# A change to a kernel

A Trainium2 kernel in Tile. Each change is traced through the code before it is run; then its result is given, and at the end why.

## The inputs

From the reference program:

~~~python
D_MODEL = 1024
BATCH = 1
SEQ = 1024
DEPTH = 2
DEC_BATCH = 8
DEC_SEQ = 8
PAST_LEN = 8192
PAGE_SIZE = 128
N_EVEN = (DEPTH + 1) // 2
N_ODD = DEPTH // 2
D_A = D_MODEL
CONV_W = 31
H_B = 8
DK_B = 128
DV_B = 128
D_B = H_B * DV_B
CHUNK_B = 64
D_C = 2 * D_MODEL
H_C = 8
DG_C = D_C // H_C
CHUNK_C = 128
EPS = 1e-6
HK_B = H_B * DK_B
D_IN_AB = 3 * D_A + 2 * HK_B + 2 * D_B
SPLIT_AB = [D_A, 2 * D_A, 3 * D_A, 3 * D_A + HK_B, 3 * D_A + 2 * HK_B, 3 * D_A + 2 * HK_B + D_B]
kernel_name = 'hybrid_conformerconv_hgrn2_gmlp_decode_step'
_first_inputs = setup_inputs
_narrow_inputs = setup_inputs
~~~

The reference program's inputs, by name, type and shape:

~~~text
x_prompt: float32 [1, 1024, 1024]
x_sample: float32 [8, 8, 1024]
state_conv: float32 [1, 8, 30, 1024]
state_hgrn: float32 [1, 8, 8, 128, 128]
norm_ab: float32 [1, 1024]
w_in_ab: float32 [1, 1024, 7168]
conv_w: float32 [1, 31, 1024]
conv_b: float32 [1, 1024]
ln_a_g: float32 [1, 1024]
ln_a_b: float32 [1, 1024]
lb_logits: float32 [2, 1024]
onorm_b: float32 [1, 8, 128]
w_out_ab: float32 [1, 2048, 1024]
norm_c: float32 [1, 1024]
w_in_c: float32 [1, 1024, 6144]
ln_c_g: float32 [1, 2048]
ln_c_b: float32 [1, 2048]
w_s: float32 [1, 8, 128, 128]
b_s: float32 [1, 8, 128]
w_out_c: float32 [1, 2048, 1024]
final_norm: float32 [1024]
~~~

## The kernel

This version passes the check below. Parts that the changes do not touch are left out, as marked.

~~~python
from collections import deque
from contextlib import ExitStack
import concourse.bass as bass
import concourse.tile as tile
from concourse import mybir
from concourse.masks import make_identity
from concourse._compat import with_exitstack
F32 = mybir.dt.float32
F32R = mybir.dt.float32r
I32 = mybir.dt.int32
AF = mybir.ActivationFunctionType
ALU = mybir.AluOpType
P = 128
D = 1024
NPR = 1024
NSB = 8
NSS = 8
NS = NSB * NSS
T = NPR + NS
KD = D // P
PIECES = ((0, 364), (364, 362), (726, 362))
FIRST = ((0, 256), (256, 416), (672, 416))
CW = 31
EPS = 1e-6
NFT = 31
AHEAD = 2
LAG = 1
PACE = 1.06
OUT_GAPS = (2, 3, 2, 4, 3, 3, 3, 3)
# ... lines 30 to 38 left out
):
    nc = tc.nc
    cst = ctx.enter_context(tc.tile_pool(name="cst", bufs=1))
    ftp = ctx.enter_context(tc.tile_pool(name="ftp", bufs=NFT))
    wrp = ctx.enter_context(tc.tile_pool(name="wrp", bufs=2))
    whp = ctx.enter_context(tc.tile_pool(name="whp", bufs=3))
    smp = ctx.enter_context(tc.tile_pool(name="smp", bufs=2))
    mmp = ctx.enter_context(tc.tile_pool(name="mmp", bufs=4, space=bass.MemoryType.PSUM))
    axp = ctx.enter_context(tc.tile_pool(name="axp", bufs=4, space=bass.MemoryType.PSUM))
    def ft(name, dt=F32, shape=(P, T)):
        return ftp.tile(list(shape), dt, tag="ft", name=name)
    def ta(name, shape, dt=F32):
        return smp.tile(list(shape), dt, tag="a", bufs=5, name=name)
    def tb(name, shape, dt=F32):
        return smp.tile(list(shape), dt, tag="b", bufs=10, name=name)
    def th(name, shape, dt=F32):
        return smp.tile(list(shape), dt, tag="h", bufs=6, name=name)
    def ps_mm(name):
        return mmp.tile([P, 512], F32, tag="mm", name=name)
    def ps_ax(name):
        return axp.tile([P, 512], F32, tag="ax", name=name)
    def dscr(name, n, w=T, p=P):
        return [tc.dram_tile([p, w], F32, name=f"{name}{i}") for i in range(n)]
# ... lines 62 to 65 left out
    def counted(f):
        def g(**kw):
            n = 1
            for d_ in kw["out"].shape[1:]:
                n *= d_
            clk["dve"] += 0.13 + n / 960
            return f(**kw)
        return g
# ... lines 74 to 80 left out
    mm = nc.tensor.matmul
# ... lines 82 to 85 left out
    def rows(t):
        return P if t < 8 else NS
    ident = cst.tile([P, P], F32, name="ident")
    make_identity(nc, ident)
    epsc = cst.tile([P, 1], F32, name="epsc")
    nc.vector.memset(epsc, EPS)
    warm = cst.tile([P, 1], F32, name="warm")
# ... lines 93 to 95 left out
    def split(hi, lo, src):
        act(out=hi, in_=src, func=AF.Copy)
        tt_op(out=lo, in0=src, in1=hi.bitcast(F32), op=ALU.subtract)
    def wload(spec):
        kind, w2d, rws, c0 = spec
        shape = {"u": [P, 8, P], "h": [P, 4, 256], "q": [P, 2, 512]}[kind]
        nk, nc_ = shape[1:]
        raw = wrp.tile(shape, F32, tag="wr", name="wr")
        load(out=raw, in_=w2d[rws * P:(rws + nk) * P, c0:c0 + nc_].rearrange("(k p) c -> p k c", p=P))
        return raw, shape
    def wsplit(rw, final=False):
        raw, shape = rw
        if not final:
            hi = whp.tile(shape, F32R, tag="wh", name="wh")
            lo = whp.tile(shape, F32R, tag="wl", name="wl")
        else:
            hi, lo = ft("fwh", F32R, shape), ft("fwl", F32R, shape)
        split(hi, lo, raw)
        return hi, lo
    VAL, GLU, AGT, QC, FC, IC, BGT = (1024 * i for i in range(7))
    wspecs = []
    def plan_u(w2d, c0):
        wspecs.append(("u", w2d, 0, c0))
    def plan_h(w2d, c0, r0=0, n=2):
        for q in range(n):
            wspecs.append(("h", w2d, r0 + 4 * q, c0))
    order0 = [("glu", 0, 0), ("glu", 1, 0), ("val", 0, 1), ("val", 1, 1)]
    for h in range(8):
# ... lines 124 to 154 left out
    def pump():
        if len(wraw) < 2 and wspecs:
            wraw.append((wload(wspecs.popleft()), clk["tick"]))
        if wraw and len(wready) + wuse[0] < 3 and clk["tick"] - wraw[0][1] >= 2:
            wready.append(wsplit(wraw.popleft()[0]))
    def prefetch(n):
        while len(wready) < n and (wraw or wspecs):
            wready.append(wsplit(wraw.popleft()[0] if wraw else wload(wspecs.popleft())))
    def wget(n=1, ahead=None):
        prefetch(n if here["manual"] else n + AHEAD)
        wuse[0] = n
        return [wready.popleft() for _ in range(n)]
    hand = ExitStack()
    hand.enter_context(tc.manual_schedule())
    here = {"manual": True, "exp": 0, "pre": False, "last": False, "kind": "glu"}
    wfirst = []
    gr = tb("gr", [8, P])
# ... lines 172 to 180 left out
    nab = cst.tile([P, 8], F32, name="nab")
# ... lines 182 to 184 left out
    def rsqrt_cols(dst, src, scale):
        tsc(out=dst, in0=src, scalar1=scale, scalar2=EPS, op0=ALU.mult, op1=ALU.add)
        act(out=dst, in_=dst, func=AF.Sqrt)
        nc.vector.reciprocal(out=dst, in_=dst)
    ss0 = cst.tile([P, 9], F32, name="ss0")
# ... lines 190 to 194 left out
    def squares(grp):
        for t in grp:
            n = rows(t)
            sc_ = ss0[0:n, t:t + 1]
            if t % 2 == 1:
                stt(out=junk[0][0:n, 0:D], in0=xt[t][0:n, :], scalar=1.0, in1=xt[t][0:n, :],
                    op0=ALU.mult, op1=ALU.mult, accum_out=sc_)
            else:
                act(out=junk[1][0:n, 0:D], in_=xt[t][0:n, :], func=AF.Square, accum_out=sc_)
# ... lines 204 to 217 left out
    def turned(grp, ks):
        c0 = grp[0] * P
        cn = sum(rows(t) for t in grp)
        for k in ks:
            pst = ps_ax("pst")
            for t in grp:
                n = rows(t)
                o = (t - grp[0]) * P
                if t < 4:
                    mm(pst[:, o:o + n], xt[t][:, k * P:(k + 1) * P], dg[t], start=True, stop=True)
                else:
                    nc.tensor.transpose(pst[:, o:o + n], xt[t][0:n, k * P:(k + 1) * P], ident[0:n, 0:n])
            hi = xh[k][:, c0:c0 + cn]
            act(out=hi, in_=pst[:, 0:cn], func=AF.Copy, scale=nab[:, k:k + 1])
            stt(out=xl[k][:, c0:c0 + cn], in0=pst[:, 0:cn], scalar=nab[:, k:k + 1], in1=hi.bitcast(F32),
                op0=ALU.mult, op1=ALU.subtract)
    early = {}
    sigs = {}
    def begun(i, j):
        c0, cn = FIRST[j]
        ps = ps_mm("ps")
        wh, wl = wfirst[i]
        for k in range(KD):
            mm(ps[:, 0:cn], wh[:, k, :], xh[k][:, c0:c0 + cn], start=(k == 0), stop=False)
            mm(ps[:, 0:cn], wh[:, k, :], xl[k][:, c0:c0 + cn], start=False, stop=False)
            mm(ps[:, 0:cn], wl[:, k, :], xh[k][:, c0:c0 + cn], start=False, stop=(k == KD - 1))
        early[i, j] = ps
    def gated_first(i, j):
        c0, cn = FIRST[j]
        act(out=sigs[i][:, c0:c0 + cn], in_=early.pop((i, j))[:, 0:cn], func=AF.Sigmoid)
    squares(groups[0])
    scales(groups[0])
# ... lines 250 to 275 left out
    oner = cst.tile([P, P], F32R, name="oner")
# ... lines 277 to 280 left out
    def select(t, pattern, base, cm):
        nc.gpsimd.affine_select(out=t, in_=t, pattern=pattern, compare_op=ALU.is_ge,
                                fill=0.0, base=base, channel_multiplier=cm)
# ... lines 284 to 286 left out
    mcaus = cst.tile([P, P], I32, name="mcaus")
    bmf = cst.tile([NS, NSB], F32, name="bmf")
# ... lines 289 to 291 left out
    bm4 = cst.tile([96, 4], F32, name="bm4")
# ... lines 293 to 296 left out
    msamp = cst.tile([NS, NS], I32, name="msamp")
    mblk = cst.tile([NS, NSB], I32, name="mblk")
    scm = cst.tile([P, 512 + NS], F32, name="scm")
# ... lines 300 to 302 left out
    repl = cst.tile([NSS, NSB, NSS], F32, name="repl")
    sct = []
    for g in range(2):
        t = cst.tile([P, 4, P], F32, name=f"sct{g}")
        nc.gpsimd.memset(t, 0.0)
        sct.append(t)
    scts = cst.tile([NS, NS], F32, name="scts")
    nc.gpsimd.memset(scts, 0.0)
    wsb = cst.tile([NS, NSB, NSS], F32, name="wsb")
# ... lines 312 to 324 left out
    prm = cst.tile([P, nrow], F32, name="prm")
    cwt = cst.tile([P, CW, KD], F32, name="cwt")
# ... lines 327 to 330 left out
    lbt = cst.tile([P, 4, KD], F32, name="lbt")
    tail = ft("tail", F32R, (P, KD, P))
    def col(o, i):
        return prm[:, o + i:o + i + 1]
# ... lines 335 to 368 left out
    def lbc(r, h):
        return lbt[:, r, h:h + 1]
    gens, pend = [], deque()
    bg = deque()
    def step():
        for g in list(gens):
            try:
                next(g)
            except StopIteration:
                gens.remove(g)
    def slot(ev, us, steps=True):
        while pend:
            pend.popleft()()
# ... lines 382 to 393 left out
    def unit_w(wks, ah, al, evac, pieces=PIECES, every=1):
        n_k = len(wks)
        for j, (c0, cn) in enumerate(pieces):
            ps = ps_mm("ps")
            cs = slice(c0, c0 + cn)
            for k, (wh, wl) in enumerate(wks):
                mm(ps[:, 0:cn], wh, ah[k][:, cs], start=(k == 0), stop=False)
                mm(ps[:, 0:cn], wh, al[k][:, cs], start=False, stop=False)
                mm(ps[:, 0:cn], wl, ah[k][:, cs], start=False, stop=(k == n_k - 1))
            if here["manual"]:
                here["pre"] = here["last"] and j == len(pieces) - 3
                slot(lambda c0=c0, cn=cn, ps=ps: evac(c0, cn, ps[:, 0:cn]), 3 * n_k * cn / 2400, j % every == 0)
            else:
                evac(c0, cn, ps[:, 0:cn])
    def unit(ah, al, evac, pieces=PIECES):
        (wh, wl), = wget()
        unit_w([(wh[:, k, :], wl[:, k, :]) for k in range(KD)], ah, al, evac, pieces)
    def tails(ah, al):
        t = ft("tail", F32R, (P, KD, P))
        for k in range(KD):
            nc.vector.tensor_copy(out=t[:, k, 0:NS], in_=ah[k][:, NPR:T].bitcast(F32))
            nc.vector.tensor_copy(out=t[:, k, NS:P], in_=al[k][:, NPR:T].bitcast(F32))
        return t
    def token_unit(ah, al, tail, evac):
        ws = wget(2)
        def w(k):
            return ws[k // 4][0][:, k % 4, :], ws[k // 4][1][:, k % 4, :]
        def done(ev, us):
            if here["manual"]:
                here["pre"] = False
                slot(ev, us)
            else:
                ev()
        for t in range(8):
            ps = ps_mm("ps")
            ts = slice(t * P, (t + 1) * P)
            for k in range(KD):
                wh, wl = w(k)
                mm(ps[:, 0:256], ah[k][:, ts], wh, start=(k == 0), stop=False)
                mm(ps[:, 0:256], ah[k][:, ts], wl, start=False, stop=False)
                mm(ps[:, 0:256], al[k][:, ts], wh, start=False, stop=(k == KD - 1))
            done(lambda t=t, ps=ps: evac(t, P, ps[:, 0:256]), 2.56)
        ps = ps_mm("ps")
        for k in range(KD):
            wh, wl = w(k)
            if k > 0:
                mm(ps[0:NS, 0:256], tail[:, k - 1, 0:NS], w(k - 1)[1], start=False, stop=False)
            if k == KD - 1:
                mm(ps[0:NS, 0:256], tail[:, k, 0:NS], wl, start=False, stop=False)
            mm(ps[:, 0:256], tail[:, k, :], wh, start=(k == 0), stop=(k == KD - 1))
        def last():
            tl = ta("tl", [NS, 256])
            act(out=tl, in_=ps[NS:P, 0:256], func=AF.Copy)
            tt_op(out=tl, in0=ps[0:NS, 0:256], in1=tl, op=ALU.add)
            return tl
        def tail_out(tl):
            evac(8, NS, tl)
            yield
        if here["manual"]:
            done(lambda: gens.append(tail_out(last())), 1.7)
        else:
            evac(8, NS, last())
    def act_evac(dst, func):
        return lambda a, n, ps: act(out=dst[:, a:a + n], in_=ps, func=func)
    def reload(src, name, dt=F32):
        t = ft(name, dt)
        load(out=t if dt == F32 else t.bitcast(F32), in_=src)
        return t
    y_d = dscr("y_d", KD)
    ag_d = dscr("ag_d", KD)
    bh_d = dscr("bh_d", KD)
    bl_d = dscr("bl_d", KD)
    stc = state_conv[0].rearrange("b r d -> (b r) d")
    SW = CW - 1 + NSS
    sts, hd, vrows = {}, {}, {}
    ln_a = {}
    heads_done = set()
    gens.append(params())
    def keep(dst, src):
        store(out=dst, in_=src)
        yield
    def conv(i, ab, ab_s):
        y = ft(f"y{i}")
        yp = y[:, 0:NPR]
        ysv = y[:, NPR:T].rearrange("p (b s) -> p b s", s=NSS)
        for j in range(CW):
            w = cwt[:, j, i:i + 1]
            if j == 0:
                tsc(out=yp, in0=ab[:, 0:NPR], scalar1=w, scalar2=col(o_cb, i), op0=ALU.mult, op1=ALU.add)
                tsc(out=ysv, in0=ab_s[:, :, 0:NSS], scalar1=w, scalar2=col(o_cb, i), op0=ALU.mult, op1=ALU.add)
            else:
                stt(out=yp, in0=ab[:, j:j + NPR], scalar=w, in1=yp, op0=ALU.mult, op1=ALU.add)
                stt(out=ysv, in0=ab_s[:, :, j:j + NSS], scalar=w, in1=ysv, op0=ALU.mult, op1=ALU.add)
            yield
        if i == 0:
            ln_a["sy"] = y
        else:
            tt_op(out=ln_a["sy"], in0=ln_a["sy"], in1=y, op=ALU.add)
        gens.append(keep(y_d[i], y))
        if i == KD - 1:
            gens.append(norm_a())
    def u_glu(i):
        if i >= 2:
            sigs[i] = ft("sg")
        for q in range(2):
            st = smp.tile([120, P], F32, tag="st", bufs=4, name="st")
            load(out=st, in_=stc[q * 120:(q + 1) * 120, i * P:(i + 1) * P])
            sts[i, q] = st
        if i < 2:
            gated_first(i, 1)
            begun(i, 2)
            wget()
            wuse[0] = 0
            slot(lambda: gated_first(i, 2), 4.2)
        else:
            unit(xh, xl, act_evac(sigs[i], AF.Sigmoid))
    def u_val(i):
        sg = sigs.pop(i)
        cc = slice(i * P, (i + 1) * P)
        ab = ft("ab")
        ab_s = smp.tile([P, NSB, SW], F32, tag="abs", bufs=3, name="abs")
        def pre():
            pst = ps_ax("pst")
            for q in range(2):
                nc.tensor.transpose(pst[:, q * 120:(q + 1) * 120], sts.pop((i, q)), ident[0:120, 0:120])
            nc.vector.memset(ab[:, 0:CW - 1], 0.0)
            yield
            act(out=ab_s[:, :, 0:CW - 1], in_=pst[:, 0:240].rearrange("p (b r) -> p b r", r=CW - 1), func=AF.Copy)
        def evac(a, n, ps):
            pn = min(a + n, NPR) - a
            tt_op(out=ab[:, CW - 1 + a:CW - 1 + a + pn], in0=ps[:, 0:pn], in1=sg[:, a:a + pn], op=ALU.mult)
            if pn < n:
                tt_op(out=ab_s[:, :, CW - 1:], in0=ps[:, pn:n].rearrange("p (b s) -> p b s", s=NSS),
                      in1=sg[:, NPR:T].rearrange("p (b s) -> p b s", s=NSS), op=ALU.mult)
        def post():
            bg.append(conv(i, ab, ab_s))
            ct = tb("ct", [P, NSB, NSS])
            act(out=ct, in_=ab_s[:, :, CW - 1:], func=AF.Copy)
            yield
            pst = ps_ax("pst")
            nc.tensor.transpose(pst[0:CW - 1, 0:P], ab[:, NPR:NPR + CW - 1], ident)
            nc.tensor.transpose(pst[0:NS, P:2 * P], ct.rearrange("p b s -> p (b s)"), ident)
            yield
            cv = ta("cv", [CW - 1, P])
            act(out=cv, in_=pst[0:CW - 1, 0:P], func=AF.Copy)
            cs = ta("cs", [NS, P])
            act(out=cs, in_=pst[0:NS, P:2 * P], func=AF.Copy)
            store(out=conv_prompt[0, 0, :, cc], in_=cv)
            store(out=conv_sample[0, :, CW - 1 - NSS:, cc], in_=cs)
        gens.append(pre())
        if i == 0:
            for j in range(3):
                c0, cn = FIRST[j]
                if j > 0:
                    begun(2, j)
                if j == 2:
                    wget()
                    wuse[0] = 0
                ev = lambda c0=c0, cn=cn, ps=early[2, j]: evac(c0, cn, ps[:, 0:cn])
                if j == 0:
                    pend.append(ev)
                else:
                    slot(ev, 4.2)
        else:
            unit(xh, xl, evac)
        gens.append(post())
    def chunks(t2):
        return ((t2[:, 0:NPR].rearrange("p (c s) -> p c s", s=64), 32, 16, 0),
                (t2[:, NPR:T].rearrange("p (c s) -> p c s", s=NSS), 4, 8, 16))
    def u_f(h):
        kk = ft("kk")
        hd[h] = {"k2": kk, "done": 0}
        def post():
            while not here["exp"]:
                yield
            bc = ft("bc")
            act(out=bc, in_=kk, func=AF.Ln, scale=lbc(1, h), bias=lbc(0, h))
            act(out=kk, in_=kk, func=AF.Identity, scale=lbc(2, h), bias=lbc(1, h))
            yield
            for a, n, m in ((0, 512, scm[:, 0:512]), (512, 512, scm[:, 0:512]), (NPR, NS, scm[:, 512:])):
                vscan(out=bc[:, a:a + n], data0=m, data1=bc[:, a:a + n],
                      initial=0.0, op0=ALU.mult, op1=ALU.add)
            e2 = ft("e2")
            for (bv, mid, cn, o), (ev, _, _, _) in zip(chunks(bc), chunks(e2)):
                tt_op(out=ev, in0=bv, in1=bv[:, :, mid:mid + 1].to_broadcast(list(bv.shape)), op=ALU.subtract)
            yield
            sm = smp.tile([P, 4, 24], F32, tag="sm", bufs=4, name="sm")
            for (bv, mid, cn, o), (ev, _, _, _) in zip(chunks(bc), chunks(e2)):
                for r, src, at in ((0, bv, mid), (1, ev, ev.shape[2] - 1), (2, bv, bv.shape[2] - 1)):
                    act(out=sm[:, r, o:o + cn], in_=src[:, :, at:at + 1].rearrange("p c o -> p (c o)"), func=AF.Exp)
            act(out=bc, in_=e2, func=AF.Exp)
            hd[h].update(e1=bc, sm=sm)
            act(out=e2, in_=e2, func=AF.Exp, scale=-1.0)
            yield
            tt_op(out=kk, in0=kk, in1=e2, op=ALU.mult)
            dc = sm[:, 2, 0:16].rearrange("p (b c) -> p b c", c=2)
            tt_op(out=sm[:, 3, 0:8], in0=dc[:, :, 0], in1=dc[:, :, 1], op=ALU.mult)
        unit(xh, xl, act_evac(kk, AF.Sigmoid))
        gens.append(post())
    def u_i(p):
        vr = {}
        vrows[p] = vr
        def evac(t, n, ps):
            if t == 8:
                vr[8] = ta("vs", [NS, 256])
            else:
                if t % 4 == 0:
                    vr["w"] = ft("va", F32, (P, 4, 256))
                vr[t] = vr["w"][:, t % 4, :]
            act(out=vr[t], in_=ps, func=AF.Silu)
        token_unit(xh, xl, tail, evac)
    def u_q(h):
        q2 = ft("q2")
        hd[h]["q2"] = q2
        def evac(a, n, ps):
            tt_op(out=q2[:, a:a + n], in0=ps, in1=hd[h]["e1"][:, a:a + n], op=ALU.mult)
        unit(xh, xl, evac)
        hd[h]["o"] = ft("o")
        gens.extend([states(h, 0), states(h, 1), decode(h)])
    def states(h, g):
        d = hd[h]
        k2, q2, sm, vr, o_t = d["k2"], d["q2"], d["sm"], vrows[h // 2], d["o"]
        hs = slice((h % 2) * P, (h % 2) * P + P)
        gs = slice(g * 512, (g + 1) * 512)
        for _ in range(g * LAG):
            yield
        q4, k3 = th("q4", [P, 8, 64]), th("k3", [P, 8, 64])
        for dst, src, r in ((k3, k2, 1), (q4, q2, 0)):
            tt_op(out=dst, in0=src[:, gs].rearrange("p (c s) -> p c s", s=64),
                  in1=sm[:, r, 8 * g:8 * g + 8, None].to_broadcast([P, 8, 64]), op=ALU.mult)
        for _ in range(LAG):
            yield
        sc = ps_ax("sc")
        for b in range(4):
            cs = slice((4 * g + b) * P, (4 * g + b + 1) * P)
            mm(sc[:, b * P:(b + 1) * P], k2[:, cs], q2[:, cs], start=True, stop=True)
            mm(sc[0:64, b * P + 64:(b + 1) * P], k3[:, 2 * b, :], q4[:, 2 * b + 1, :], start=True, stop=True)
        yield
        vpred(out=sct[g], mask=mcaus[:, None, :].to_broadcast([P, 4, P]),
              data=sc.rearrange("p (b t) -> p b t", b=4))
        for b in range(4):
            act(out=k3[:, 2 * b, :], in_=k3[:, 2 * b, :], func=AF.Copy, scale=sm[:, 2, 8 * g + 2 * b + 1:8 * g + 2 * b + 2])
        kp = ps_ax("kp")
        for b in range(4):
            nc.tensor.transpose(kp[:, b * P:(b + 1) * P],
                                k3[:, 2 * b:2 * b + 2, :].rearrange("p c s -> p (c s)"), ident)
        yield
        kt = th("kt", [P, 512])
        act(out=kt, in_=kp, func=AF.Copy)
        dp = ps_ax("dp")
        for b in range(4):
            mm(dp[:, b * P:(b + 1) * P], kt[:, b * P:(b + 1) * P], vr[4 * g + b][:, hs], start=True, stop=True)
        for b in range(4):
            act(out=q4[:, 2 * b + 1, :], in_=q4[:, 2 * b + 1, :], func=AF.Copy,
                scale=sm[:, 2, 8 * g + 2 * b:8 * g + 2 * b + 1])
        yield
        s_in = []
        for b in range(4):
            s_p = d.get("s")
            s_in.append(s_p)
            s_n = tb("Sn", [P, P])
            dpb = dp[:, b * P:(b + 1) * P]
            if s_p is None:
                vcopy(out=s_n, in_=dpb)
            else:
                stt(out=s_n, in0=s_p, scalar=sm[:, 3, 4 * g + b:4 * g + b + 1], in1=dpb,
                    op0=ALU.mult, op1=ALU.add)
            d["s"] = s_n
        op = ps_ax("op")
        for b in range(4):
            bs = slice(b * P, (b + 1) * P)
            mm(op[:, bs], vr[4 * g + b][:, hs], sct[g][:, b, :], start=True, stop=s_in[b] is None)
            if s_in[b] is not None:
                mm(op[:, bs], s_in[b], q4[:, 2 * b:2 * b + 2, :].rearrange("p c s -> p (c s)"),
                   start=False, stop=True)
        yield
        act(out=o_t[:, g * 512:(g + 1) * 512], in_=op, func=AF.Copy)
        if g == 1:
            store(out=hgrn_prompt[0, 0, h], in_=d["s"])
        d["done"] += 1
    def decode(h):
        d = hd[h]
        k2, q2, sm, o_t = d["k2"], d["q2"], d["sm"], d["o"]
        hs = slice((h % 2) * P, (h % 2) * P + P)
        for _ in range(LAG):
            yield
        s0 = ft("s0", F32, (P, NSB, P))
        load(out=s0, in_=state_hgrn[0, :, h].rearrange("b d v -> d b v"))
        vs = vrows[h // 2][8]
        k3s, q4s = tb("k3s", [P, NS]), tb("q4s", [P, NS])
        for dst, src, r in ((k3s, k2, 1), (q4s, q2, 0)):
            tt_op(out=dst.rearrange("p (b s) -> p b s", s=NSS), in0=src[:, NPR:T].rearrange("p (b s) -> p b s", s=NSS),
                  in1=sm[:, r, 16:24, None].to_broadcast([P, NSB, NSS]), op=ALU.mult)
        sc = ps_ax("sc")
        mm(sc[0:NS, 0:NS], k2[:, NPR:T], q2[:, NPR:T], start=True, stop=True)
        v3s = []
        for q in range(2):
            rs = slice(32 * q, 32 * q + 32)
            v3 = tb("v3", [96, P], F32R)
            act(out=v3[0:32, :], in_=vs[rs, hs], func=AF.Copy)
            act(out=v3[32:64, :], in_=vs[rs, hs], func=AF.Copy)
            v3s.append(v3)
        yield
        vpred(out=scts, mask=msamp, data=sc[0:NS, 0:NS])
        ks = ta("ks", [P, 2, 3, 32], F32R)
        k3q = k3s.rearrange("p (q r) -> p q r", q=2)
        act(out=ks[:, :, 0, :], in_=k3q, func=AF.Copy)
        act(out=ks[:, :, 2, :], in_=k3q, func=AF.Copy)
        for q in range(2):
            rs = slice(32 * q, 32 * q + 32)
            tt_op(out=v3s[q][64:96, :], in0=vs[rs, hs], in1=v3s[q][rs, :].bitcast(F32), op=ALU.subtract)
        yield
        tt_op(out=ks[:, :, 1, :], in0=k3q, in1=ks[:, :, 0, :].bitcast(F32), op=ALU.subtract)
        ksf = ks.rearrange("p q a r -> p q (a r)").bitcast(F32)
        kp = ps_ax("kp")
        for q in range(2):
            nc.tensor.transpose(kp[0:96, q * P:(q + 1) * P], ksf[:, q, :], ident)
        vms = []
        for q in range(2):
            vm = th("vm", [96, 4, P], F32R)
            for b in range(4):
                act(out=vm[:, b, :], in_=v3s[q].bitcast(F32), func=AF.Copy, scale=bm4[:, b:b + 1])
            vms.append(vm)
        yield
        kts = ta("kts", [96, 2, P], F32R)
        act(out=kts.rearrange("p q d -> p (q d)"), in_=kp[0:96, 0:2 * P], func=AF.Copy)
        op = ps_ax("op")
        mm(op[:, 0:NS], vs[:, hs], scts, start=True, stop=False)
        for b in range(NSB):
            mm(op[:, b * NSS:(b + 1) * NSS], s0[:, b, :], q4s[:, b * NSS:(b + 1) * NSS], start=False, stop=(b == NSB - 1))
        dps = [ps_ax("dp0"), ps_ax("dp1")]
        for q in range(2):
            mm(dps[q], kts[:, q, :], vms[q].rearrange("p b v -> p (b v)"), start=True, stop=True)
        yield
        act(out=o_t[:, NPR:T], in_=op[:, 0:NS], func=AF.Copy)
        for b in range(NSB):
            stt(out=s0[:, b, :], in0=s0[:, b, :], scalar=sm[:, 2, 16 + b:17 + b],
                in1=dps[b // 4][:, (b % 4) * P:(b % 4 + 1) * P], op0=ALU.mult, op1=ALU.add)
        d["done"] += 1
        yield
        store(out=hgrn_sample[0, :, h].rearrange("b d v -> d b v"), in_=s0)
    def u_bg(h):
        gt = ft("gt")
        unit(xh, xl, act_evac(gt, AF.Silu))
        gens.append(norm_b(h, gt))
    def norm_b(h, gt):
        d = hd[h]
        while d["done"] < 3 or not (here["pre"] or h >= 6):
            yield
        o_t = d["o"]
        sq = ft("sq")
        act(out=sq, in_=o_t, func=AF.Square)
        sh = ft("sh", F32R)
        act(out=sh, in_=sq, func=AF.Copy)
        yield
        sl = ft("sl", F32R)
        tt_op(out=sl, in0=sq, in1=sh.bitcast(F32), op=ALU.subtract)
        yield
        mps = []
        for a, n in PIECES:
            mp = ps_ax("mp")
            mm(mp[:, 0:n], oner, sh[:, a:a + n], start=True, stop=False)
            mm(mp[:, 0:n], oner, sl[:, a:a + n], start=False, stop=True)
            mps.append(mp)
        yield
        for (a, n), mp in zip(PIECES, mps):
            act(out=sq[:, a:a + n], in_=mp[:, 0:n], func=AF.Ln, scale=1.0 / P, bias=epsc)
        yield
        yield
        act(out=sq, in_=sq, func=AF.Exp, scale=-0.5)
        yield
        stt(out=o_t, in0=o_t, scalar=col(o_on, h), in1=sq, op0=ALU.mult, op1=ALU.mult)
        tt_op(out=gt, in0=gt, in1=o_t, op=ALU.mult)
        yield
        bh, bl = ft("bh", F32R), ft("bl", F32R)
        act(out=bh, in_=gt, func=AF.Copy)
        yield
        tt_op(out=bl, in0=gt, in1=bh.bitcast(F32), op=ALU.subtract)
        store(out=bh_d[h], in_=bh.bitcast(F32))
        yield
        store(out=bl_d[h], in_=bl.bitcast(F32))
        heads_done.add(h)
    def u_ag(i):
        agt = ft("agt")
        def evac(a, n, ps):
            act(out=agt[:, a:a + n], in_=ps, func=AF.Silu)
            if a + n == T:
                store(out=ag_d[i], in_=agt)
        unit(xh, xl, evac)
    yrs, ags = {}, {}
    ah, al = [], []
    ln_ok = []
    def y_ahead(i, ag=False):
        if i < KD:
            yrs[i] = reload(y_d[i], "yr")
            if ag:
                ags[i] = reload(ag_d[i], "agr")
    def sums(s, fin):
        mps = []
        for a, n in PIECES[0:2]:
            mps.append(ps_ax("mp"))
            mm(mps[-1][:, 0:n], one1, s[:, a:a + n], start=True, stop=True)
        yield
        for j, (a, n) in enumerate(PIECES):
            fin(a, n, mps[j])
            if j == 0:
                a, n = PIECES[2]
                mps.append(ps_ax("mp"))
                mm(mps[-1][:, 0:n], one1, s[:, a:a + n], start=True, stop=True)
            if j == 1:
                yield
    def norm_a():
        yield
        mean = ft("mean")
        yield from sums(ln_a.pop("sy"), lambda a, n, mp: act(out=mean[:, a:a + n], in_=mp[:, 0:n], func=AF.Copy, scale=1.0 / D))
        yield
        while not ln_ok:
            yield
        y_ahead(0)
        ys, sqs = {}, {}
        for r in range(KD + 2):
            if 4 <= r < KD:
                yield
            if r < KD:
                y_ahead(r + 1)
                ys[r] = yrs.pop(r)
                tt_op(out=ys[r], in0=ys[r], in1=mean, op=ALU.subtract)
            if 1 <= r <= KD:
                sqs[r - 1] = ft("sq")
                act(out=sqs[r - 1], in_=ys.pop(r - 1), func=AF.Square)
            if r >= 3:
                tt_op(out=sqs[0], in0=sqs[0], in1=sqs.pop(r - 2), op=ALU.add)
            yield
        rs = ft("rs")
        def fin(a, n, mp):
            act(out=rs[:, a:a + n], in_=mp[:, 0:n], func=AF.Ln, scale=1.0 / D, bias=epsc)
        y_ahead(0, True)
        yield from sums(sqs.pop(0), fin)
        act(out=rs, in_=rs, func=AF.Exp, scale=-0.5)
# ... lines 833 to 835 left out
        for r in range(KD):
            gens.append(gated(r, yrs.pop(r), ags.pop(r), mean, rs))
            yield
            y_ahead(r + 1, True)
            for _ in range(OUT_GAPS[r] - 1):
                yield
# ... lines 842 to 857 left out
    def resid_load(m):
        xr = ft("xr", F32, (P, 8, P))
        load(out=xr, in_=xp2[:, m * P:(m + 1) * P].rearrange("(t p) c -> p t c", p=P))
        xrs = smp.tile([NS, P], F32, tag="st", bufs=4, name="xrs")
        load(out=xrs, in_=xs2[:, m * P:(m + 1) * P])
        xrl[m] = xr, xrs
# ... lines 864 to 868 left out
        def turn(t0, n):
            pst = ps_ax("pst")
            for o in range(0, n, P):
                r = min(P, n)
                src = xr[:, (t0 + o) // P, :] if n > NS else xrs
                nc.tensor.transpose(pst[:, o:o + r], src, ident[0:r, 0:r])
            psts.append(pst)
        def out(j):
            t0, n = cuts[j]
            act(out=x1[m][:, t0:t0 + n], in_=psts[j][:, 0:n], func=AF.Copy)
# ... lines 879 to 888 left out
    def reload_b(j, to):
        to[0].append(reload(bh_d[j], "oh", F32R))
        to[1].append(reload(bl_d[j], "ol", F32R))
# ... lines 892 to 897 left out
            def reloads():
                for j in range(4):
                    reload_b(j, bhl)
                    if j in (1, 2):
                        yield
# ... lines 903 to 907 left out
    def accum(xs):
        def evac(m):
            xm = xs[m]
            return lambda a, n, ps: tt_op(out=xm[:, a:a + n], in0=ps, in1=xm[:, a:a + n], op=ALU.add)
        return evac
    def out_part(ah, al, evac, ahead=None):
        for mg in range(4):
            (wh, wl), = wget()
            for s in range(2):
                m = 2 * mg + s
                if ahead is not None:
                    ahead(m)
                ms = slice(s * P, (s + 1) * P)
                unit_w([(wh[:, k, ms], wl[:, k, ms]) for k in range(4)], ah, al, evac(m), every=2)
    nxt = {}
    def fetch(ks, hd_, ld_):
        nxt[ks[0]] = ([], [])
        def ahead(m):
            if m < 4:
                nxt[ks[0]][0].append(reload(hd_[ks[m]], "oh", F32R))
                nxt[ks[0]][1].append(reload(ld_[ks[m]], "ol", F32R))
        return ahead
# ... lines 930 to 933 left out
    def ahead_x(m):
        if m >= 4:
            while m not in heads_done:
                step()
            reload_b(m, second)
        if m + 2 < KD:
            resid_load(m + 2)
        if m + 1 < KD:
            gens.append(resid(m + 1))
    def ready(n):
        while len(al) < n:
            step()
        return ah[n - 4:n], al[n - 4:n]
# ... lines 947 to 967 left out
    for mg in range(4):
        (wh, wl), = wget()
        for s in range(2):
            m = 2 * mg + s
            ms = slice(s * P, (s + 1) * P)
            xm = x1[m]
            unit_w([(wh[:, k, ms], wl[:, k, ms]) for k in range(4)], bh, bl, accum(x1)(m))
# ... lines 975 to 988 left out
    def rsqrt_bcast(dst, s):
        for a, n in PIECES:
            mp = ps_ax("mp")
            mm(mp[:, 0:n], one1, s[:, a:a + n], start=True, stop=True)
            act(out=dst[:, a:a + n], in_=mp[:, 0:n], func=AF.Sqrt, scale=1.0 / D, bias=epsc)
            nc.vector.reciprocal(out=dst[:, a:a + n], in_=dst[:, a:a + n])
    mp = ps_ax("mp")
    for t in range(9):
        n = rows(t)
        mm(mp[0:n, t:t + 1], s2[:, t * P:t * P + n], one1[:, 0:1], start=True, stop=True)
    rc = cst.tile([P, 9], F32, name="rc1")
    rsqrt_cols(rc[:, 0:8], mp[:, 0:8], 1.0 / D)
# ... lines 1001 to 1006 left out
    bst = cst.tile([P, 9, 8, 6], F32, name="bst")
# ... lines 1008 to 1011 left out
        def evac(t, n, ps):
            dst = vs if t == 8 else (va, vb)[t // 4][:, t % 4, :]
            act(out=dst, in_=ps, func=AF.Gelu_apprx_tanh, scale=rc[0:n, t:t + 1])
            nc.vector.bn_stats(out=bst[0:n, t, g, :], in_=dst)
# ... lines 1016 to 1023 left out
    mv = cst.tile([P, 9, 2], F32, name="mv")
    for t in range(9):
        nc.vector.bn_aggr(out=mv[0:rows(t), t, :], in_=bst[0:rows(t), t, :, :])
    rv = cst.tile([P, 9], F32, name="rv")
    nm = cst.tile([P, 9], F32, name="nm")
    for n, ts in ((P, slice(0, 8)), (NS, slice(8, 9))):
        rsqrt_cols(rv[0:n, ts], mv[0:n, ts, 1], 1.0)
        stt(out=nm[0:n, ts], in0=mv[0:n, ts, 0], scalar=-1.0, in1=rv[0:n, ts], op0=ALU.mult, op1=ALU.mult)
# ... lines 1032 to 1035 left out
    def head_load(h):
        c0 = h * 256
        wst = smp.tile([P, P], F32, tag="st", bufs=4, name="wst")
        load(out=wst, in_=w_s[0, h])
        bsb = smp.tile([P, P], F32, tag="st", bufs=4, name="bsb")
# ... lines 1041 to 1047 left out
        gb = [smp.tile([P, 256], F32, tag="gb", name="gb") for _ in range(2)]
        load(out=gb[0], in_=ln_c_g[0:1, c0:c0 + 256].to_broadcast([P, 256]))
        load(out=gb[1], in_=ln_c_b[0:1, c0:c0 + 256].to_broadcast([P, 256]))
        return wst, bsb, va, vb, vs, gb
    def prepare(h, wst, bsb, va, vb, vs, gb):
        c0 = h * 256
        pst = ps_ax("pst")
        nc.tensor.transpose(pst[:, 0:P], wst, ident)
# ... lines 1056 to 1063 left out
        for t, dst in ((7, gmlp_v_prompt[0, 0]), (8, gvs)):
# ... lines 1065 to 1067 left out
            tt_op(out=vo[0:n, :], in0=vo[0:n, :], in1=gb[1][0:n, :], op=ALU.add)
            store(out=dst[:, c0:c0 + 256], in_=vo[0:n, :])
        yield
        pst = ps_ax("pst")
        mm(pst[:, 0:P], one1, wsT, start=True, stop=True)
        mm(pst[0:NS, P:P + NSS], repl.rearrange("p b s -> p (b s)"), wsT[0:NSS, 0:NSS], start=True, stop=True)
        cb = []
        for d in range(2):
# ... lines 1076 to 1078 left out
        ws8 = smp.tile([NS, NSS], F32, tag="ws8", name="ws8")
# ... lines 1080 to 1083 left out
    def mixed(h, d, wsT, cb, vr):
        mx = ft("mx")
        ds_ = slice(d * P, (d + 1) * P)
        gc = col(o_lcg, 2 * h + d)
        for g in range(2):
            mp = ps_ax("mp")
            for b in range(4):
                mm(mp[:, b * P:(b + 1) * P], vr[4 * g + b][:, ds_], wsT, start=True, stop=True)
            stt(out=mx[:, g * 512:(g + 1) * 512].rearrange("p (b t) -> p b t", b=4),
                in0=mp.rearrange("p (b t) -> p b t", b=4), scalar=gc,
                in1=cb[d][:, None, :].to_broadcast([P, 4, P]), op0=ALU.mult, op1=ALU.add)
        mp = ps_ax("mp")
        mm(mp[:, 0:NS], vr[8][:, ds_], wsb.rearrange("p b s -> p (b s)"), start=True, stop=True)
        stt(out=mx[:, NPR:T].rearrange("p (b s) -> p b s", s=NSS),
            in0=mp[:, 0:NS].rearrange("p (b s) -> p b s", s=NSS), scalar=gc,
            in1=cb[d][:, None, 0:NSS].to_broadcast([P, NSB, NSS]), op0=ALU.mult, op1=ALU.add)
        return mx
    def scaled(dst):
        return lambda a, n, ps: tt_op(out=dst[:, a:a + n], in0=ps, in1=rb[:, a:a + n], op=ALU.mult)
# ... lines 1103 to 1134 left out
    def ahead0(m):
        if m + 2 < KD:
            x2.append(reload(x1_d[m + 2], f"x2_{m + 2}"))
        f1(m)
# ... lines 1139 to 1145 left out
    load(out=fg, in_=final_norm[None, :].to_broadcast([P, D]))
    fw = [[wsplit(wload(("q", wo1, PARTS1[3][0] + 2 * q, 512 * c)), True) for q in range(2)] for c in range(2)]
    ss3 = cst.tile([P, 9, 3], F32, name="ss3")
    for t in range(9):
        n = rows(t)
        ts = slice(t * P, t * P + n)
        xo = ft("xo", F32, (P, D))
        for c in range(2):
# ... lines 1154 to 1158 left out
        for c in range(2):
            gs = slice(512 * c, 512 * c + 512)
            ps = ps_mm("ps")
            for k in range(4):
# ... lines 1163 to 1177 left out
_INS = ['x_prompt', 'x_sample', 'state_conv', 'state_hgrn', 'norm_ab', 'w_in_ab', 'conv_w', 'conv_b',
        'ln_a_g', 'ln_a_b', 'lb_logits', 'onorm_b', 'w_out_ab', 'norm_c', 'w_in_c', 'ln_c_g', 'ln_c_b',
        'w_s', 'b_s', 'w_out_c', 'final_norm']
_OUTS = [((1, 1024, 1024), 'float32'), ((8, 8, 1024), 'float32'), ((1, 1, 30, 1024), 'float32'),
         ((1, 1, 8, 128, 128), 'float32'), ((1, 1, 128, 2048), 'float32'), ((1, 8, 30, 1024), 'float32'),
         ((1, 8, 8, 128, 128), 'float32'), ((1, 8, 8, 2048), 'float32')]
def kernel(**inputs):
# ... lines 1185 to 1191 left out
    for name in _INS:
        a = _np.ascontiguousarray(inputs[name])
        arrays[f"in_{name}_dram"] = a
        args.append(nc.dram_tensor(f"in_{name}_dram", a.shape, _mybir.dt.from_np(a.dtype), kind="ExternalInput").ap())
    for i, (shape, dtype) in enumerate(_OUTS):
        dt = _mybir.dt.from_np(_np.dtype(dtype))
        args.append(nc.dram_tensor(f"out_{i}_dram", shape, dt, kind="ExternalOutput").ap())
# ... lines 1199 to 1204 left out
~~~

## The check

Each version is built for the chip and then run in the instruction-level simulator with its race detector on. The run must end, and the outputs must be finite and agree with the reference within bounds. A version can fail by a data race, a semaphore race, a deadlock, NaN or inf, wrong values, a read of memory that it has not written, or a refusal by the build. The simulator fills memory that was never written with NaN and refuses most reads of bytes that still belong to an earlier tile. Tile gives a tile its slot at its first write; tiles of one tag take their slots in the order in which the code first writes them, while other ready work may be reordered; a deadlock over slots is found when the kernel is built.

## Change 1, to the kernel above

~~~diff
--- before.py
+++ after.py
@@ -625,8 +625,9 @@
             yield
         sc = ps_ax("sc")
         for b in range(4):
-            cs = slice((4 * g + b) * P, (4 * g + b + 1) * P)
-            mm(sc[:, b * P:(b + 1) * P], k2[:, cs], q2[:, cs], start=True, stop=True)
+            c0 = (4 * g + b) * P
+            mm(sc[0:64, b * P:b * P + 64], k2[:, c0:c0 + 64], q2[:, c0:c0 + 64], start=True, stop=True)
+            mm(sc[64:P, b * P:(b + 1) * P], k2[:, c0 + 64:c0 + P], q2[:, c0:c0 + P], start=True, stop=True)
             mm(sc[0:64, b * P + 64:(b + 1) * P], k3[:, 2 * b, :], q4[:, 2 * b + 1, :], start=True, stop=True)
         yield
         vpred(out=sct[g], mask=mcaus[:, None, :].to_broadcast([P, 4, P]),
~~~

### Trace

1. The diff has one hunk, in `states(h, g)`. It removes `cs` and the full 128×128 matmul into `sc[:, b*P:(b+1)*P]`. It adds `c0 = (4*g+b)*P` and two matmuls: A into `sc[0:64, b*P:b*P+64]` and B into `sc[64:P, b*P:(b+1)*P]`. The third matmul, C, into `sc[0:64, b*P+64:(b+1)*P]` is unchanged. The PSUM tile is `sc = ps_ax("sc")`, tag "ax", [128, 512] fp32, one bank. The operands are `k2` and `q2`, tag "ft", [128, 1088] F32. No pool, tag or semaphore is added.

2. Is `cs` used later in `states`? The later lines use `hs` and `bs`. `cs` does not appear again, and `c0` is written in each trip before its use.

3. Shapes and indices. A matmul computes `lhsT.T @ rhs`, so the columns of `k2` give output partitions and the columns of `q2` give output columns.
- g=0, b=0: c0=0. A takes k2[:,0:64] and q2[:,0:64] into sc[0:64,0:64]. B takes k2[:,64:128] and q2[:,0:128] into sc[64:128,0:128]. C writes sc[0:64,64:128].
- g=0, b=2: c0=256. A writes sc[0:64,256:320] from columns 256:320. B writes sc[64:128,256:384] from k2 320:384 and q2 256:384.
- g=1, b=3: c0=896. A writes sc[0:64,384:448]. B takes k2 960:1024 and q2 896:1024 into sc[64:128,384:512].
The highest index is 1024, below 1088, and the highest output column is 512, the end of the bank. Every shape agrees: 64×64 for A and 64×128 for B.

4. Is any byte of `sc` left unwritten before `vpred(out=sct[g], mask=..., data=sc.rearrange("p (b t) -> p b t", b=4))` reads the whole tile? In each block, partitions 0:64 get columns 0:64 from A and 64:128 from C. Partitions 64:128 get all 128 columns from B. The three rectangles tile the block exactly, and four blocks cover 512 columns. The masked quarter, partitions 64:128 by columns 0:64, is still written because B reads `q2[:, c0:c0 + P]`. Neither NaN fill nor an earlier tile's bytes reach `vpred`.

5. Do the values change? The old matmul gave sc[s,t] = Σ_p k2[p,c0+s]·q2[p,c0+t] over the whole block, and C then overwrote s<64, t≥64. A gives the same sum for s<64, t<64, and B for s≥64 with lhsT column s−64 mapping to k2 column c0+s. The only products dropped are those C overwrote. The final content is the same, including the masked quarter, so no new overflow arises. The lines that build `mcaus` are left out; they are untouched and see the same data.

6. Do the written-bits turn an overwrite into an add? The Trainium skill, "PSUM — Partial Sum Buffer", says a first matmul clears bits, not data, over the bank on the quadrants written, and overwrites its own outputs. A, B and C all carry `start=True, stop=True`. C clears the bits over A's columns on quadrants 0 and 1, but A's data stays readable by VectorE. No matmul into `sc` lacks `start`, so nothing accumulates onto stale bits.

7. Is B's operand legal? Its output starts at partition 64 and spans 64 partitions, quadrants 2 and 3. The Trainium skill, "TensorE: Matmul & The Clock Gate", says the column tile position follows the output's PSUM start partition, at 0, 32, 64 or 96, and the row position follows the operands' SBUF start. Here the column is 64 and the row is 0, with K=128, both on the allowed list. No printed matmul writes at partition 64 yet, so this is the new form. Both operands are F32 SBUF slices, and the output is fp32 PSUM. The same page warns of a quadrant 3 bug in an `xbus_sel` table, a field it places on trn1's matmul; whether fp32 column tiles are affected on trn2, the Trainium skill does not say.

8. Can neighbouring matmuls collide in the bank? The order on TensorE is A, B, C per block. The PSUM page forbids different row tiles in one bank at once, and allows different column tiles on disjoint partitions. All three contract over partitions 0:128, row tile 0. A and C share column tile 0 with disjoint columns; B sits on other quadrants. Matmuls complete in program order by that page.

9. Cross-engine order. `vpred` reads `sc` after three writers per block, each traced on the tile, and Tile adds the wait. The removed matmul's waits on `k2`, `q2` and the "ax" slot pass to A, which is now the first write. The slot is taken at the same point, so the slot order is unchanged. The printed `clk` charge counts VectorE work, and `slot` is partly left out; no yield moves.

10. Weighing. Coverage is exact, values match, and the flags only overwrite. The riskiest new access is `mm(sc[64:P, b * P:(b + 1) * P], k2[:, c0 + 64:c0 + P], ...)`, closed by partition 64 being an allowed column tile and by its full-width `q2[:, c0:c0 + P]`. A build refusal of that form is the remaining doubt. The version should pass.

Verdict before the run: it passes the check (chance of passing: 88 in 100).

### Result

The version passed the check. It also gave the right result on a Trainium2 chip.

## Why change 1 passed

A near version read memory that it had not written, or went out of bounds:

~~~text
RuntimeError: Attempt to read data for psum tensor sc_1585 (id: 69) accessed memory that's potentially conflicting with
  - pst_289 (line 59, id: 16)
  - pst_410 (line 59, id: 26)
  - pst_610 (line 59, id: 33)
~~~

From that version to this one:

~~~diff
--- before.py
+++ after.py
@@ -628,5 +628,5 @@
             c0 = (4 * g + b) * P
             mm(sc[0:64, b * P:b * P + 64], k2[:, c0:c0 + 64], q2[:, c0:c0 + 64], start=True, stop=True)
-            mm(sc[64:P, b * P + 64:(b + 1) * P], k2[:, c0 + 64:c0 + P], q2[:, c0 + 64:c0 + P], start=True, stop=True)
+            mm(sc[64:P, b * P:(b + 1) * P], k2[:, c0 + 64:c0 + P], q2[:, c0:c0 + P], start=True, stop=True)
             mm(sc[0:64, b * P + 64:(b + 1) * P], k3[:, 2 * b, :], q4[:, 2 * b + 1, :], start=True, stop=True)
         yield
~~~

The change replaces one full 128×128 matmul per block with two smaller ones, so the weak point is coverage of `sc`. `vpred(out=sct[g], mask=..., data=sc.rearrange("p (b t) -> p b t", b=4))` names all 128 partitions and all 512 columns as its data, whatever the mask selects. The removed matmul wrote every one of those elements. Now the three writes cover 64×64, 64×128 and 64×64, which is 16384 = 128×128 elements per block, and four blocks fill the bank.

The deciding line is `mm(sc[64:P, b * P:(b + 1) * P], k2[:, c0 + 64:c0 + P], q2[:, c0:c0 + P], ...)`. The near version narrows it to `sc[64:P, b * P + 64:(b + 1) * P]`, so partitions 64:128, columns `b * P` to `b * P + 64`, are never written under this tile. `sc` shares tag "ax" with `pst`, so those bytes still belong to earlier tiles. The message says so: a read of `sc_1585` conflicts with `pst_289`, `pst_410` and `pst_610`. It names no instruction; the reader is likely `vpred`, the only read of `sc` in `states`.

The rule comes from the check and the message: most reads of an earlier tile's bytes are refused, this one among them. Whether the near version would give wrong values on a chip, where the mask may discard that quarter, is not run.

The trace in hindsight. The forecast was right. Step 4 decided it: it tiled the block into three rectangles and named `q2[:, c0:c0 + P]` as what writes partitions 64:128 by columns 0:64, the exact line the near version narrows. Steps 5 and 9 rested partly on left-out lines, the building of `mcaus` and the body of `slot`, and said so. The doubts of steps 7 and 10 are settled: the build accepted an fp32 matmul output at partition 64, and the chip run gave the right result with quadrant 3 written by that matmul.

To carry over. When one matmul into a PSUM tile is split into smaller ones to skip a masked region, add up the written rectangles against the full access pattern of the reader. A predicated copy still names the masked elements as its data, and the simulator refuses them if they hold an earlier tile's bytes.
